# Moving the modulation column sums from ones-matmuls to TensorE transposes plus a VectorE row reduction, with a new sum and take schedule and new use of the `tps` banks

A Trainium2 kernel in raw Bass, reviewed for correctness before it was run.

## The reference

~~~python
import math
import jax, jax.numpy as jnp
from jax import lax
import numpy as np
D_MODEL = 2048
BATCH = 1
SEQ = 256
DEPTH = 2
D_MIX = D_MODEL
HEAD_DIM = 128
N_HEADS_A = 8
N_HEADS_B = 8
D_A = N_HEADS_A * HEAD_DIM
D_B = N_HEADS_B * HEAD_DIM
IDX_HEADS = 16
IDX_DIM = 64
TOPK_MAX = 256
Q_BLOCK = 128
RET_CHUNK = 128
N_BUCKETS = 32
MAX_EXACT = 16
MAX_DISTANCE = 128
ROPE_BASE = 10000.0
EPS = 1e-6
IN_SIZES = (D_A, HEAD_DIM, HEAD_DIM, D_A, IDX_HEADS * IDX_DIM, IDX_DIM, IDX_HEADS, D_B, D_B, D_B, D_B)
N_IN = 2 * D_A + 2 * HEAD_DIM + IDX_HEADS * IDX_DIM + IDX_DIM + IDX_HEADS + 4 * D_B
def rmsnorm(x, g):
    xf = x.astype(jnp.float32)
    y = xf * lax.rsqrt(jnp.mean(xf * xf, axis=-1, keepdims=True) + EPS)
    return (y * g.astype(jnp.float32)).astype(x.dtype)
def head_groupnorm(x, g):
    xf = x.astype(jnp.float32)
    mu = jnp.mean(xf, axis=-1, keepdims=True)
    var = jnp.mean(jnp.square(xf - mu), axis=-1, keepdims=True)
    y = (xf - mu) * lax.rsqrt(var + EPS)
    B, S, H, D = x.shape
    return (y.reshape(B, S, H * D) * g.astype(jnp.float32)).astype(x.dtype)
def rotary(x, pos):
    half = x.shape[-1] // 2
    inv = ROPE_BASE ** (-jnp.arange(half, dtype=jnp.float32) / half)
    ang = pos.astype(jnp.float32)[..., None] * inv
    cos = jnp.cos(ang)[:, :, None, :]
    sin = jnp.sin(ang)[:, :, None, :]
    xf = x.astype(jnp.float32)
    x1, x2 = xf[..., :half], xf[..., half:]
    return jnp.concatenate([x1 * cos - x2 * sin, x1 * sin + x2 * cos], axis=-1).astype(x.dtype)
def t5_bucket(rel):
    rel = jnp.maximum(rel, 0)
    relf = jnp.maximum(rel, 1).astype(jnp.float32)
    large = MAX_EXACT + (jnp.log(relf / MAX_EXACT) / math.log(MAX_DISTANCE / MAX_EXACT)
                         * (N_BUCKETS - MAX_EXACT)).astype(jnp.int32)
    large = jnp.minimum(large, N_BUCKETS - 1)
    return jnp.where(rel < MAX_EXACT, rel, large)
def sparse_attention(q, k, v, q_idx, k_idx, w_idx, pos, rel_bias):
    B, S, H, Dh = q.shape
    n_blk = S // Q_BLOCK
    top_k = min(TOPK_MAX, S // 4)
    scale = HEAD_DIM ** -0.5
    key_pos = jnp.arange(S)
    def block(xs):
        qb, qib, wb, pb, start = xs
        t = start + jnp.arange(Q_BLOCK)
        dots = jnp.einsum('bqhd,bsd->bqhs', qib, k_idx).astype(jnp.float32)
        I = jnp.einsum('bqh,bqhs->bqs', wb.astype(jnp.float32), jax.nn.relu(dots))
        causal = key_pos[None, :] <= t[:, None]
        I = jnp.where(causal[None], I, -jnp.inf)
        _, sel = lax.top_k(I, top_k)
        valid = sel <= t[None, :, None]
        ks = jax.vmap(lambda kb, ib: kb[ib])(k, sel)
        vs = jax.vmap(lambda vb, ib: vb[ib])(v, sel)
        ps = jax.vmap(lambda pb_, ib: pb_[ib])(pos, sel)
        bias = rel_bias[t5_bucket(pb[:, :, None] - ps)]
        bias = jnp.moveaxis(bias, -1, 2).astype(jnp.float32)
        logits = jnp.einsum('bqhd,bqkd->bqhk', qb, ks).astype(jnp.float32) * scale + bias
        logits = jnp.where(valid[:, :, None, :], logits, -jnp.inf)
        p = jax.nn.softmax(logits, axis=-1).astype(v.dtype)
        return jnp.einsum('bqhk,bqkd->bqhd', p, vs)
    def to_blocks(a):
        return a.reshape((B, n_blk, Q_BLOCK) + a.shape[2:]).swapaxes(0, 1)
    xs = (to_blocks(q), to_blocks(q_idx), to_blocks(w_idx), to_blocks(pos),
          jnp.arange(n_blk) * Q_BLOCK)
    out = lax.map(block, xs)
    return out.swapaxes(0, 1).reshape(B, S, H, Dh)
def retention(q, k, v):
    B, S, H, D = q.shape
    C = RET_CHUNK
    nC = S // C
    log_g = jnp.log1p(-jnp.exp2(-5.0 - jnp.arange(H, dtype=jnp.float32)))
    i = jnp.arange(C, dtype=jnp.float32)
    diff = i[:, None] - i[None, :]
    dmask = jnp.where(diff >= 0, jnp.exp(log_g[:, None, None] * jnp.maximum(diff, 0.0)), 0.0)
    qc = q.astype(jnp.float32).reshape(B, nC, C, H, D)
    kc = k.astype(jnp.float32).reshape(B, nC, C, H, D)
    vc = v.astype(jnp.float32).reshape(B, nC, C, H, D)
    s_in = jnp.einsum('bnihd,bnjhd->bnhij', qc, kc) * dmask
    intra = jnp.einsum('bnhij,bnjhd->bnihd', s_in, vc)
    zeta = jnp.exp(log_g[None, :] * (C - 1.0 - i)[:, None])
    u = jnp.einsum('bnjhd,bnjhe->bnhde', kc * zeta[None, None, :, :, None], vc)
    g_chunk = jnp.exp(log_g * C)[None, :, None, None]
    def step(R, u_n):
        return g_chunk * R + u_n, R
    _, R_prev = lax.scan(step, jnp.zeros((B, H, D, D), jnp.float32), u.swapaxes(0, 1))
    R_prev = R_prev.swapaxes(0, 1)
    xi = jnp.exp(log_g[None, :] * (i + 1.0)[:, None])
    cross = jnp.einsum('bnihd,bnhde->bnihe', qc, R_prev) * xi[None, None, :, :, None]
    return (intra + cross).reshape(B, S, H, D)
def first_inputs(seed: int = 0) -> dict:
    key = jax.random.key(seed)
    ks = jax.random.split(key, 12)
    f32 = jnp.float32
    x = jax.random.normal(ks[0], (BATCH, SEQ, D_MODEL), f32)
    c = jax.random.normal(ks[1], (BATCH, D_MODEL), f32)
    positions = jnp.broadcast_to(jnp.arange(SEQ, dtype=jnp.int32)[None, :], (BATCH, SEQ))
    rel_bias = 0.5 * jax.random.normal(ks[2], (N_BUCKETS, N_HEADS_A), f32)
    norm_gain = 1.0 + 0.05 * jax.random.normal(ks[3], (DEPTH, D_MODEL), f32)
    w_mod = 0.5 * D_MODEL ** -0.5 * jax.random.normal(ks[4], (DEPTH, D_MODEL, 3 * D_MODEL), f32)
    b_mod = 0.02 * jax.random.normal(ks[5], (DEPTH, 3 * D_MODEL), f32)
    w_in = D_MODEL ** -0.5 * jax.random.normal(ks[6], (DEPTH, D_MODEL, N_IN), f32)
    q_norm_gain = 1.0 + 0.05 * jax.random.normal(ks[7], (DEPTH, HEAD_DIM), f32)
    k_norm_gain = 1.0 + 0.05 * jax.random.normal(ks[8], (DEPTH, HEAD_DIM), f32)
    ret_norm_gain = 1.0 + 0.05 * jax.random.normal(ks[9], (DEPTH, D_B), f32)
    w_out = D_MIX ** -0.5 * jax.random.normal(ks[10], (DEPTH, D_MIX, D_MODEL), f32)
    return {"x": x, "c": c, "positions": positions, "rel_bias": rel_bias,
            "norm_gain": norm_gain, "w_mod": w_mod, "b_mod": b_mod, "w_in": w_in,
            "q_norm_gain": q_norm_gain, "k_norm_gain": k_norm_gain,
            "ret_norm_gain": ret_norm_gain, "w_out": w_out}
def first_block(x, c, positions, rel_bias, norm_gain, w_mod, b_mod, w_in,
              q_norm_gain, k_norm_gain, ret_norm_gain, w_out):
    B, S, _ = x.shape
    split_points = [int(p) for p in np.cumsum(IN_SIZES)[:-1]]
    c_act = jax.nn.silu(c)
    for l in range(DEPTH):
        mod = c_act @ w_mod[l] + b_mod[l]
        shift, scale, gate = jnp.split(mod, 3, axis=-1)
        h = rmsnorm(x, norm_gain[l]) * (1.0 + scale[:, None, :]) + shift[:, None, :]
        proj = h @ w_in[l]
        q_a, k_a, v_a, g_a, q_i, k_i, w_i, q_b, k_b, v_b, g_b = jnp.split(proj, split_points, axis=-1)
        q_a = rmsnorm(q_a.reshape(B, S, N_HEADS_A, HEAD_DIM), q_norm_gain[l])
        k_a = rmsnorm(k_a, k_norm_gain[l])
        att = sparse_attention(q_a, k_a, v_a, q_i.reshape(B, S, IDX_HEADS, IDX_DIM), k_i, w_i,
                               positions, rel_bias)
        y_a = att.reshape(B, S, D_A) * jax.nn.silu(g_a)
        q_b = rotary(q_b.reshape(B, S, N_HEADS_B, HEAD_DIM), positions)
        k_b = rotary(k_b.reshape(B, S, N_HEADS_B, HEAD_DIM), positions) * (HEAD_DIM ** -0.5)
        ret = retention(q_b, k_b, v_b.reshape(B, S, N_HEADS_B, HEAD_DIM))
        y_b = head_groupnorm(ret, ret_norm_gain[l]).astype(x.dtype) * jax.nn.silu(g_b)
        y = jnp.concatenate([y_a, y_b], axis=-1) @ w_out[l]
        x = x + gate[:, None, :] * y
    return x
DEPTH_2 = 1
PLE_DIM = 256
D_CONV = D_MODEL // 2
CONV_K = 3
D_REC = D_MODEL // 2
HG_HEAD_DIM = 128
HG_HEADS = D_REC // HG_HEAD_DIM
HG_VDIM = D_REC // HG_HEADS
CHUNK = 64
LB_FLOOR = 1e-30
IN_SPLITS = [D_CONV, D_CONV, D_CONV, D_CONV,
             D_REC, D_REC, D_REC, D_REC,
             D_MODEL, D_MODEL]
IN_COLS = sum(IN_SPLITS)
def rmsnorm_2(x, g):
    xf = x.astype(jnp.float32)
    y = xf * lax.rsqrt(jnp.mean(xf * xf, axis=-1, keepdims=True) + EPS)
    return (y * g.astype(jnp.float32)).astype(x.dtype)
def causal_dwconv3(u, w):
    up = jnp.pad(u, ((0, 0), (CONV_K - 1, 0), (0, 0)))
    s = u.shape[1]
    return up[:, 0:s] * w[0] + up[:, 1:s + 1] * w[1] + up[:, 2:s + 2] * w[2]
def hgrn2_chunked(q, k, v, log_f):
    bn, sn, h, kd = q.shape
    vd = v.shape[-1]
    n = sn // CHUNK
    def to_chunks(t):
        return t.reshape(bn, n, CHUNK, h, t.shape[-1]).transpose(1, 0, 3, 2, 4)
    qc, kc, vc, fc = to_chunks(q), to_chunks(k), to_chunks(v), to_chunks(log_f)
    causal = jnp.tril(jnp.ones((CHUNK, CHUNK), dtype=bool))[:, :, None]
    causal_f = causal.astype(jnp.float32)
    def step(state, inp):
        qn, kn, vn, fn = inp
        b = jnp.cumsum(fn, axis=2)
        inter = jnp.einsum('bhtk,bhkv->bhtv', qn * jnp.exp(b), state)
        diff = b[:, :, :, None, :] - b[:, :, None, :, :]
        decay = jnp.exp(jnp.where(causal, diff, 0.0)) * causal_f
        a = jnp.einsum('bhtk,bhtsk,bhsk->bhts', qn, decay, kn)
        o = inter + jnp.einsum('bhts,bhsv->bhtv', a, vn)
        b_last = b[:, :, -1:, :]
        state = (jnp.exp(b_last[:, :, 0, :])[..., None] * state
                 + jnp.einsum('bhsk,bhsv->bhkv', kn * jnp.exp(b_last - b), vn))
        return state, o
    s0 = jnp.zeros((bn, h, kd, vd), jnp.float32)
    _, o = lax.scan(step, s0, (qc, kc, vc, fc))
    return o.transpose(1, 0, 3, 2, 4).reshape(bn, sn, h, vd)
def second_inputs(seed: int = 0) -> dict:
    key = jax.random.key(seed)
    ks = jax.random.split(key, 16)
    f32 = jnp.float32
    nrm = lambda k, shp: jax.random.normal(k, shp, f32)
    return {
        "x": nrm(ks[0], (BATCH, SEQ, D_MODEL)),
        "p": nrm(ks[1], (DEPTH_2, BATCH, SEQ, PLE_DIM)),
        "norm_mix_g": 1.0 + 0.02 * nrm(ks[2], (DEPTH_2, D_MODEL)),
        "w_in": nrm(ks[3], (DEPTH_2, D_MODEL, IN_COLS)) * D_MODEL ** -0.5,
        "conv_w": nrm(ks[4], (DEPTH_2, CONV_K, D_CONV)) * CONV_K ** -0.5,
        "lb_param": 0.1 * nrm(ks[5], (DEPTH_2, D_REC)),
        "hg_norm_g": 1.0 + 0.02 * nrm(ks[6], (DEPTH_2, D_REC)),
        "w_a_out": nrm(ks[7], (DEPTH_2, D_CONV, D_MODEL)) * D_CONV ** -0.5,
        "w_b_out": nrm(ks[8], (DEPTH_2, D_REC, D_MODEL)) * D_REC ** -0.5,
        "w_o": nrm(ks[9], (DEPTH_2, D_MODEL, D_MODEL)) * D_MODEL ** -0.5,
        "ple_norm_g": 1.0 + 0.02 * nrm(ks[10], (DEPTH_2, D_MODEL)),
        "w_ple_gate": nrm(ks[11], (DEPTH_2, D_MODEL, D_MODEL)) * D_MODEL ** -0.5,
        "w_ple_proj": nrm(ks[12], (DEPTH_2, PLE_DIM, D_MODEL)) * PLE_DIM ** -0.5,
        "final_norm_g": 1.0 + 0.02 * nrm(ks[13], (D_MODEL,)),
    }
def second_block(x, p, norm_mix_g, w_in, conv_w, lb_param, hg_norm_g, w_a_out, w_b_out,
              w_o, ple_norm_g, w_ple_gate, w_ple_proj, final_norm_g):
    dt = x.dtype
    bn, sn, _ = x.shape
    lb_sm = jax.nn.softmax(lb_param.astype(jnp.float32), axis=0)
    lb_all = jnp.cumsum(lb_sm, axis=0) - lb_sm[0]
    split_idx = [int(s) for s in np.cumsum(IN_SPLITS)[:-1]]
    for i in range(DEPTH_2):
        h = rmsnorm_2(x, norm_mix_g[i])
        u = h @ w_in[i]
        c_g, b_g, xa, za, q, fl, iv, og, ga, gb = jnp.split(u, split_idx, axis=-1)
        ya = b_g * causal_dwconv3(c_g * xa, conv_w[i]) * jax.nn.silu(za)
        lb = jnp.clip(lb_all[i], 0.0, 1.0 - 1e-6)
        flf = fl.astype(jnp.float32)
        log_f = jnp.logaddexp(jnp.log(jnp.maximum(lb, LB_FLOOR)),
                              jnp.log1p(-lb) + jax.nn.log_sigmoid(flf))
        kk = (1.0 - lb) * jax.nn.sigmoid(-flf)
        hshape = (bn, sn, HG_HEADS, HG_HEAD_DIM)
        o = hgrn2_chunked(jax.nn.silu(q.astype(jnp.float32)).reshape(hshape),
                          kk.reshape(hshape),
                          iv.astype(jnp.float32).reshape(bn, sn, HG_HEADS, HG_VDIM),
                          log_f.reshape(hshape))
        o = o * lax.rsqrt(jnp.mean(o * o, axis=-1, keepdims=True) + EPS)
        o = o.reshape(bn, sn, D_REC) * hg_norm_g[i].astype(jnp.float32)
        yb = o.astype(dt) * jax.nn.silu(og)
        m = jax.nn.sigmoid(ga) * (ya @ w_a_out[i]) + jax.nn.sigmoid(gb) * (yb @ w_b_out[i])
        x = x + m @ w_o[i]
        gate = jax.nn.sigmoid(rmsnorm_2(x, ple_norm_g[i]) @ w_ple_gate[i])
        x = x + gate * (p[i] @ w_ple_proj[i])
    return rmsnorm_2(x, final_norm_g)
def setup_inputs(seed=0):
    out = dict(first_inputs(seed))
    for name, value in second_inputs(seed + 1).items():
        if name != "x":
            out[name + "_2"] = value
    return out
def reference(
    x, c, positions, rel_bias, norm_gain, w_mod, b_mod, w_in, q_norm_gain, k_norm_gain,
    ret_norm_gain, w_out, p_2, norm_mix_g_2, w_in_2, conv_w_2, lb_param_2, hg_norm_g_2,
    w_a_out_2, w_b_out_2, w_o_2, ple_norm_g_2, w_ple_gate_2, w_ple_proj_2, final_norm_g_2,
):
    x = first_block(
        x, c, positions, rel_bias, norm_gain, w_mod, b_mod, w_in, q_norm_gain, k_norm_gain,
        ret_norm_gain, w_out,
    )
    return second_block(
        x, p_2, norm_mix_g_2, w_in_2, conv_w_2, lb_param_2, hg_norm_g_2, w_a_out_2, w_b_out_2,
        w_o_2, ple_norm_g_2, w_ple_gate_2, w_ple_proj_2, final_norm_g_2,
    )
_drawn_inputs = setup_inputs
def setup_inputs(seed=0):
    import zlib
    import numpy as np
    out = dict(_drawn_inputs(seed))
    spreads = {}
    factors = {'q_norm_gain': 8.0,
     'k_norm_gain': 8.0,
     'ret_norm_gain': 4.968,
     'norm_mix_g_2': 4.236,
     'hg_norm_g_2': 64.0,
     'ple_norm_g_2': 64.0,
     'final_norm_g_2': 7.743,
     'p_2': 8.0,
     'w_ple_gate_2': 8.0,
     'w_ple_proj_2': 8.0}
    for name, (base, spread) in spreads.items():
        noise = np.random.default_rng([zlib.crc32(name.encode()), seed]).standard_normal(out[name].shape)
        drawn = base * np.exp(spread * noise) if base else spread * noise
        out[name] = __import__('jax').numpy.asarray(drawn.astype(out[name].dtype))
    for name, factor in factors.items():
        out[name] = (out[name] * factor).astype(out[name].dtype)
    return out
~~~

## The kernel before

This version passed the check below.

Parts that the change does not touch are left out, as marked.

~~~python
from contextlib import ExitStack, contextmanager
import math
import numpy as np
import concourse.bass as bass
from concourse import mybir
F32 = mybir.dt.float32
F32R = mybir.dt.float32r
BF16 = mybir.dt.bfloat16
I32 = mybir.dt.int32
U8 = mybir.dt.uint8
ALU = mybir.AluOpType
ACT = mybir.ActivationFunctionType
AX = mybir.AxisListType.X
ds = bass.ds
P = 128
D = 2048
S = 256
M = S // P
KT = D // P
DEPTH = 2
HD = 128
NH = 8
DA = NH * HD
IH, ID = 16, 64
TOPK = min(256, S // 4)
NB = 32
EXACT, MAXD = 16, 128
EPS = 1e-6
SCALE = HD ** -0.5
CH = 512
QA = 0
KA = QA + DA
VA = KA + HD
GA = VA + HD
QI = GA + DA
KI = QI + IH * ID
WI = KI + ID
QB = WI + IH
KB = QB + DA
VB = KB + DA
GB = VB + DA
N_IN = GB + DA
NCH = N_IN // CH
TAIL = N_IN - NCH * CH
IN2 = 6 * D
C_ID = 0
C_MASK = C_ID + P
C_INV = C_MASK + 2 * P
C_QG = C_INV + HD // 2
C_KG = C_QG + M * NH
C_NB = C_KG + M * NH
C_EPS = C_NB + 1
C_HPI = C_EPS + 1
C_PW = C_HPI + 1
C_SEL = C_PW + 2
C_TH = C_SEL + 2
C_N = C_TH + NB - EXACT - 1
# ... lines 58 to 64 left out
LEVELS = 7
KPG = P // NB
CHUNKS = [6, 5, 4, 3, 2, 1, 0, 7, 8, 9, 10, 11, 12, 13]
FULL = (1, 3, 5, 7)
PIECES = [{3: FULL, 4: FULL, 5: FULL, 6: (1, 3), 7: (7,), 8: FULL, 9: FULL, 10: FULL, 11: FULL, 12: (1, 5, 7), 13: (3, 7),
           15: (1, 3), 16: FULL, 17: FULL, 18: (1, 3)},
          {1: (3, 7), 2: (1, 3, 7), 3: (1, 3, 7), 4: (1, 5), 5: (1, 5), 6: (1, 3), 8: (1, 3)}]
FRONT = 3
SLOTS = 8 + FRONT
MOD_AT = (0, 2, 3, 5, 6, 7, 9, 10)
W_AT = (1, 4, 8)
RAW = 4
SPL = 4
TURNS = {p + 1: p for p in range(8)}
MOD_AFTER = {2: 2, 6: 3, 9: 4, 12: 5, 16: 6, 20: 7}
LAYER = NCH + 1 + 4 + 4
# ... lines 81 to 129 left out
def build(nc, x, c, positions, rel_bias, norm_gain, w_mod, b_mod, w_in, q_norm_gain, k_norm_gain, ret_norm_gain,
# ... lines 131 to 133 left out
    with ctx:
        def sb(name, shape, dt=F32):
            return ctx.enter_context(nc.sbuf_tensor(name, shape, dt))
        def sem(name):
            return ctx.enter_context(nc.semaphore(name))
# ... lines 139 to 236 left out
        acc = ctx.enter_context(nc.psum_tensor("acc", [P, 2, M, CH], F32))
        tps = ctx.enter_context(nc.psum_tensor("tps", [P, 2, CH], F32))
        sps = ctx.enter_context(nc.psum_tensor("sps", [P, 2, CH], F32))
# ... lines 240 to 243 left out
        gates = nc.dram_tensor("gates", (DEPTH * KT, P), F32, kind="Internal").ap()
        embedded = nc.dram_tensor("embedded", (S, D), F32, kind="Internal").ap()
# ... lines 246 to 414 left out
        REC, GATES = 4096, 8192
        W2_PARTS = [(REC, 2), (REC + 1024, 4), (REC + 3072, 2), (GATES, 8)]
        CG, BG, XA, ZA = 0, 1024, 2048, 3072
        CONV_PAIRS = [(CG, BG), (XA, ZA), (CG + CH, XA + CH), (BG + CH, ZA + CH)]
        def slots_of_chunks():
            plan, item, piece = [{}, {}], 0, 8 * 4
            for l in range(DEPTH):
                for k in range(0 if l else FRONT, NCH + 5):
                    rows, mods = [], {}
                    for j in range(4):
                        rows.append(item % RAW)
                        item += 1
                        if 2 * j + 1 in PIECES[l].get(k, ()):
                            mods[2 * j + 1] = piece // 8, piece % 8, item % RAW
                            item, piece = item + 1, piece + 1
                    plan[l][k] = rows, mods
                assert item % RAW == 0 and piece % 8 == 0
            return plan
        PLAN = slots_of_chunks()
        SUM_AT, TAKE_AT = {}, {}
        for l in range(DEPTH):
            for k in range(0 if l else FRONT, NCH + 5):
                for x, (n, q, slot) in PLAN[l][k][1].items():
                    if q == 7:
                        SUM_AT[n], TAKE_AT[n] = (l, k, 7), (l, k + 1, 3)
                        if 8 <= k < 11:
                            at = k if x == 1 else k + 1
                            SUM_AT[n], TAKE_AT[n] = (l, at, 1), (l, at, 5)
                        if k == 11:
                            SUM_AT[n], TAKE_AT[n] = (l, k + 1, 2), (l, k + 1, 6)
                        if (l, k) == (0, 12):
                            SUM_AT[n], TAKE_AT[n] = (l, k, 2), (l, k, 6)
                        if k == 13:
                            SUM_AT[n], TAKE_AT[n] = (l, k + 2, 7), (l, k + 3, 3)
                        if k == 18:
                            SUM_AT[n], TAKE_AT[n] = (l, k, 5), None
        SUMS, TAKES = ({v: n for n, v in d.items() if v} for d in (SUM_AT, TAKE_AT))
        def home(n):
            return (macc_h if n in (5, 6, 7, 11) else macc)[:, n % 2, :, :]
        block = ctx.enter_context(nc.Block())
        @block.sync
        def _(sp):
            free = Seen(sp, raw_read)
            def slot_free(t):
                if t >= RAW:
                    modulation, count = first_slots[t - RAW]
                    if modulation:
                        sp.wait_ge(mod_read, count)
                    else:
                        sp.wait_ge(raw_read, count)
            def mod_pair(i, j):
                slot = mod_t(i, j) % RAW
                slot_free(mod_t(i, j))
                for b in range(2):
                    sp.dma_start(raw[:, slot, :, :].rearrange("p (k a) n -> p k a n", a=2)[:, :, b, :],
# ... lines 470 to 478 left out
            sp.dma_start(xres[:, :, :], x_rows).then_inc(s_x, 16)
            sp.dma_start(vcol[0:96, 0:P], b_mod.rearrange("l (k p) -> (l k) p", p=P)).then_inc(s_vec, 16)
            sp.dma_start(vcol[96:128, 0:P], norm_gain.rearrange("l (k p) -> (l k) p", p=P)).then_inc(s_vec, 16)
            for name, ap in (("norm_mix_g_2", norm_mix_g_2), ("hg_norm_g_2", hg_norm_g_2), ("ple_norm_g_2", ple_norm_g_2),
                             ("lb_param_2", lb_param_2), ("ret_norm_gain", ret_norm_gain),
# ... lines 484 to 487 left out
            for j in range(2, RAW):
                mod_pair(0, j)
            def pieces(src, col, n, width=CH, kts=4):
                for j in range(RAW):
                    sp.wait_ge(raw_read, free.next(2))
                    sp.dma_start(raw[:, j, 0:kts, 0:width], src(j, col, width)).then_inc(raw_landed[j], 16)
            def land_pair(slot, src):
                sp.wait_ge(raw_read, free.next(2))
                sp.dma_start(raw[:, slot, :, :].rearrange("p (k a) n -> p k (a n)", a=2), src).then_inc(raw_landed[slot], 16)
            def land(slot, src, width=CH):
                sp.wait_ge(raw_read, free.next(2))
                sp.dma_start(raw[:, slot, :, 0:width], src).then_inc(raw_landed[slot], 16)
            def first_weights(i, g):
                slot = w_t(i, g) % RAW
# ... lines 502 to 554 left out
        def _(pe):
# ... lines 556 to 564 left out
            def layer_pair(p):
# ... lines 566 to 569 left out
                for e in range(2):
                    for m in range(M):
                        o, col = e * S + m * P, (2 * p + e) * P
                        tr = pe.transpose(tps[:, p % 2, o:o + P], xl[:, m, col:col + P], ident)
                    tr.then_inc(turned, 1)
            def layer_ready(x):
                if x < 6:
                    layer_pair(x + 2)
                if x < 8:
                    t_lo.skip(2)
                    pe.wait_ge(turn_lo, t_lo.ahead(2))
            def gemm(turns, halves, group, width=CH, side=None, side_per=None, at=None,
                     ready=None, reads=1, by_rows=False):
                assert turns == 1 or not at
                base = taken.n % 2
                def last_by_rows(n):
                    buf = (n // group + base) % 2
                    for m in range(M):
                        for x, (slot, kts) in enumerate(halves[n:]):
# ... lines 589 to 597 left out
                            if m == 1:
                                mm.then_inc(split_used, 1)
                        if m == 0:
                            mm.then_inc(first_rows, 1)
                def body(t, first):
                    for x, (slot, kts) in enumerate(halves):
# ... lines 604 to 609 left out
                            ready(x)
                        if x % group == 0:
                            pe.wait_ge(acc_taken, taken.next())
                        pe.wait_ge(raw_read, lo.next(reads))
                        for u, kt in enumerate(kts):
                            for m in range(M):
                                hi_m, lo_m = (a[:, kt, m * P:(m + 1) * P] for a in (ht_hi, ht_lo))
                                start, stop = x % group == 0 and u == 0, x % group == group - 1 and u == len(kts) - 1
                                o = acc[:, buf, m, 0:width]
                                pe.matmul(o, hi_m, w_hi[:, slot, u, 0:width], start=start, stop=False)
                                pe.matmul(o, hi_m, w_lo[:, slot, u, 0:width], start=False, stop=False)
                                mm = pe.matmul(o, lo_m, w_hi[:, slot, u, 0:width], start=False, stop=stop)
                        mm.then_inc(split_used, 1)
                        if at:
                            l, k = at[0], at[1] + x // 8
                            if x % 8 in PLAN[l][k][1]:
                                lo.skip(2)
                            if (l, k, x % 8) in SUMS:
                                n = SUMS[l, k, x % 8]
                                if 8 <= k < 12:
                                    pe.wait_ge(qt_ready, qtr.ahead(2))
                                if k == 12:
                                    pe.wait_ge(rqt_ready, rq.ahead(2))
                                mod_sums(home(n))
                        if side:
                            side(t, x, first)
                per = {taken: len(halves) // group, lo: len(halves)}
                if turns == 1:
                    body(0, True)
                elif side:
                    body(0, True)
                    with loop(pe, turns - 1, {**per, **(side_per or {})}) as i:
                        body(i + 1, False)
                else:
                    with loop(pe, turns, per) as i:
                        body(i, False)
            def chunk_halves(n):
                return [(h % SPL, (2 * h, 2 * h + 1)) for h in range(8)] * n
            early = [0]
            def early_pair(p, source, wait):
                if p == 0:
                    early[0] = t_lo.n
                wait(p)
                for e in range(2):
                    pe.wait_ge(turn_lo, t_lo.ahead(0))
                    for m in range(M):
                        o = e * S + m * P
                        tr = pe.transpose(tps[:, p % 2, o:o + P], source(2 * p + e, m), ident)
                tr.then_inc(turned, 2)
                t_lo.skip(2)
            def early_side(at, source, wait):
                def side(t, x, first):
                    if at < x <= at + 6:
                        early_pair(x - at - 1, source, wait)
                return side
            def late_side(source, wait):
                def side(t, x, first):
                    if x == 3 or x == 4:
                        early_pair(x + 3, source, wait)
                return side
            def early_ready(x):
                if x < 8:
                    pe.wait_ge(turn_lo, early[0] + 2 * x + 4)
            def x_columns(k, m):
                return xres[:, m, k * P:(k + 1) * P]
            pe.wait_ge(s_const, 16)
            pe.wait_ge(s_c, 16)
            pe.transpose(tps[:, 0, P:P + KT], xn[0:KT, 0, 0, :], ident[0:KT, 0:KT]).then_inc(vec_turned, 1)
            m_taken = Seen(pe, mod_taken)
            m_ready = Seen(pe, mod_ready)
            def mod_sums(src):
                pe.wait_ge(mod_taken, m_taken.next())
                m_taken.skip(1)
                pe.wait_ge(mod_ready, m_ready.next())
                for e in range(2):
                    for j in range(4):
                        mm = pe.matmul(tps[:, 1, 4 * e + j:4 * e + j + 1], src[:, e, j * P:(j + 1) * P], ones,
                                       start=True, stop=True)
                mm.then_inc(mod_summed, 2)
            def spread_keys(n):
                if n >= 4:
                    pe.wait_ge(onehot_ready, n - 3)
                w, g0 = (S, 2 * n) if n < 16 else (P, 4 * (n - 16))
                b_t = bucket_b[:, 0:S] if n < 16 else bucket_b[:, S:S + P]
                for e in range(CH // w):
                    at = P * (g0 + e)
                    mm = pe.matmul(key_cols(n)[:, e * w:(e + 1) * w], key_pick[:, at:at + P], b_t, start=True, stop=True)
                mm.then_inc(keys_spread, 1)
            def look_up(n):
                if n % 4 == 0 and n >= 8:
                    pe.wait_ge(bias_ready, n // 4 - 1)
                pe.wait_ge(onehot_ready, n + 1)
                w = S if n < 16 else P
                for e in range(CH // w):
                    for m in range(w // P):
                        c = (n % 4 * (CH // w) + e) * KPG * NH + m * S
                        for b in range(3):
                            mm = pe.matmul(bias_cols(n)[:, c:c + KPG * NH], onehot[:, n % 4, e * w + m * P:e * w + (m + 1) * P],
                                           rb_parts[:, b, :], start=b == 0, stop=b == 2)
                mm.then_inc(onehot_used, 1)
            def mod_slot(i, j):
                t = mod_t(i, j)
                if j == 0:
                    pe.wait_ge(mod_taken, 1 + 2 * i)
                pe.wait_ge(raw_landed[t % RAW], landed_start(t))
                for u in range(2):
                    c_col = v2("c", 2 * j + u).broadcast_to([P, 32])
                    for b in range(2):
                        g = 32 * (2 * b + u)
                        mm = pe.matmul(tps[g:g + 32, 1, :], c_col, raw[:, t % RAW, 2 * u + b, :], start=j == 0, stop=j == 7)
                mm.then_inc(mod_read, 1)
            def mod_slots(i, first, count):
                for j in range(first, first + count):
                    mod_slot(i, j)
            def pair_sums():
                m_taken.skip(2)
                pe.wait_ge(mod_ready, m_ready.next())
                for j in range(4):
                    mm = pe.matmul(tps[:, 1, 2 * j:2 * j + 2], mrows[:, j * P:(j + 1) * P], picks, start=True, stop=True)
                mm.then_inc(mod_summed, 2)
            def turn_rows(k):
                pe.wait_ge(xs_ready, M * (k // 4 + 1))
                if k:
                    pe.wait_ge(xt_ready, k // 2)
                for e in range(2):
                    for m in range(M):
                        o = e * S + m * P
                        tr = pe.transpose(tps[:, 0, o:o + P], xs[:, m, (k + e) * P:(k + e + 1) * P], ident)
                tr.then_inc(xt_turned, 1)
            def quarter_half(i, g, h):
                if g == 0:
                    t_lo.skip(2)
                    pe.wait_ge(turn_lo, t_lo.ahead(2))
                pe.wait_ge(raw_read, lo.next())
                slot = (2 * FRONT * i + 2 * g + h) % SPL
                for u in range(2):
                    kt = 4 * i + 2 * h + u
                    for m in range(M):
# ... lines 748 to 751 left out
                        mm = pe.matmul(o, lo_m, w_hi[:, slot, u, :], start=False, stop=kt == KT - 1)
                mm.then_inc(split_used, 1)
            pe.wait_ge(pick_ready, 1)
            for j in range(NB - EXACT - 1):
# ... lines 756 to 766 left out
            for j in range(24):
# ... lines 768 to 772 left out
                if j == 14:
                    pe.wait_ge(s_vec, 16 * 10)
                    pe.transpose(tps[:, 0, 0:P], vcol[:, 0:P], ident)
                    pe.transpose(tps[:, 0, P:P + NV2], xn[0:NV2, 0, 0, :], ident[0:NV2, 0:NV2]).then_inc(vec_turned, 1)
                if j == 18:
                    pe.wait_ge(vec_ready, 2)
# ... lines 779 to 810 left out
            def index_queries(g):
                for b in range(2):
                    for m in range(M):
                        o = QI + (2 * g + b) * P
                        tr = pe.transpose(tps[:, 0, b * S + m * P:b * S + (m + 1) * P], proj[:, m, o:o + P], ident)
                tr.then_inc(qi_turned, 1)
            def index_dots(b):
                for e in range(2):
# ... lines 819 to 823 left out
            def index_start(t, x, first):
                if x == 12:
                    pe.wait_ge(acc_taken, taken.ahead(1))
                    pe.wait_ge(k_ready, kr.next())
                    for m in range(M):
                        tr = pe.transpose(tps[:, 0, m * P:(m + 1) * P], xn[:, 0, m, :], ident)
                    tr.then_inc(k_turned, 1)
                if x == 14:
                    pe.wait_ge(kt_ready, ktt.next())
                    index_queries(0)
            def index(t, x, first):
                if x % 2 == 0:
                    k = x // 2
                    if k % 2 == 0:
                        pe.wait_ge(qit_ready, qit.next())
                    index_dots(k % 2)
                    if k % 2 and k < 7:
                        index_queries(k // 2 + 1)
            def gate_columns(l):
                pe.wait_ge(mod_taken, 1 + 12 * (l + 1))
                pe.transpose(tps[0:KT, 0, 0:P], modc[:, l * 48 + 32:l * 48 + 48], ident).then_inc(gate_turned, 1)
            def gate_and_keys(l, x):
                if x == 10:
                    pe.wait_ge(k_ready, kr.next())
                    for m in range(M):
                        tr = pe.transpose(tps[:, 0, S + m * P:S + (m + 1) * P], xn[:, 1, m, :], ident)
                    tr.then_inc(k_turned, 1)
            def heads(t, x, first):
                if first and x == 0:
                    pe.wait_ge(kt_ready, ktt.next())
                    pe.wait_ge(mod_taken, m_taken.ahead(1))
                if x % 8 == 5:
                    pe.wait_ge(mod_taken, m_taken.ahead(1))
                if t == 2 and x == 3:
                    gate_columns(l)
                if t == 2 and x == 5:
                    pe.wait_ge(gate_rows, gt.next())
                for b in range(2):
                    if x % 8 == 0:
                        pe.wait_ge(qn_ready, qn.next())
                        for m in range(M):
                            tr = pe.transpose(tps[:, b, m * P:(m + 1) * P], xn[:, b, m, :], ident)
                        tr.then_inc(qn_turned, 1)
                    if x % 8 == 2:
                        pe.wait_ge(qt_ready, qtr.next())
# ... lines 869 to 872 left out
                    if x % 8 == 5:
                        pe.wait_ge(probs_ready, prb.next())
                        for n in range(3):
                            tr = pe.transpose(tps[:, b, n * P:(n + 1) * P], lg[:, b, n * P:(n + 1) * P], ident)
                        tr.then_inc(probs_turned, 1)
                    if x % 8 == 7:
                        pe.wait_ge(pt_ready, ptr.next())
# ... lines 880 to 884 left out
            def retention(l, u):
# ... lines 886 to 896 left out
                if u < 16 and n == 0:
                    pe.wait_ge(mod_taken, m_taken.ahead(1))
                for b in range(2):
                    h = 2 * p + b
                    if u < 16 and n == 0:
                        pe.wait_ge(rot_done, rd.next())
                        for w, col in enumerate((QB, KB)):
                            for m in range(M):
                                tr = pe.transpose(tps[:, b, w * S + m * P:w * S + (m + 1) * P],
                                                  proj[:, m, col + h * HD:col + (h + 1) * HD], ident)
                        tr.then_inc(rqk_turned, 1)
                    if u < 16 and n == 2:
                        if p == 0:
                            pe.wait_ge(y_ready, yr.ahead(2))
                        pe.wait_ge(rqt_ready, rq.next())
                        pe.wait_ge(ret_taken, rt.next())
# ... lines 913 to 915 left out
            def gated_outputs(l):
                def wait(p):
                    if p == 0:
                        pe.wait_ge(y_ready, yr.ahead(2))
                    if p >= NH // 2:
                        pe.wait_ge(yg_ready, NH // 2 * (l - 1) + p + 1)
# ... lines 922 to 931 left out
            def embedding_turned(t, x, first):
                if x == 11:
                    pe.wait_ge(p_landed, 16)
                    for k in range(2):
                        for m in range(M):
                            o = k * S + m * P
                            tr = pe.transpose(tps[:, 0, o:o + P], p_in[:, m, k * P:(k + 1) * P], ident)
                    tr.then_inc(p_turned, 1)
            def next_layer(t, x, first):
                if x == 2:
                    pe.wait_ge(mod_taken, m_taken.ahead(1))
                    layer_pair(0)
                    layer_pair(1)
            for l in range(DEPTH):
                if l:
                    pe.wait_ge(mod_taken, m_taken.ahead(1))
                    gemm(1, chunk_halves(2), 8, at=(l, 0), ready=layer_ready)
                if l:
# ... lines 950 to 958 left out
                if l == 0:
                    gemm(1, chunk_halves(2), 8, at=(l, 15), ready=early_ready,
                         side=late_side(output_columns, gated_outputs(l)))
                    gemm(1, chunk_halves(2), 8, at=(l, 17), side=embedding_turned)
                    pe.wait_ge(p_lo, 1)
                    gemm(1, [(j, (4, 5)) for j in range(4)], 1, reads=2, side=next_layer)
                else:
# ... lines 966 to 972 left out
            def hgrn_scores(w):
# ... lines 974 to 989 left out
                for lv in range(3):
                    h = 64 >> lv
                    for m, c0 in enumerate(at):
                        for s0 in range(0, P, 2 * h):
                            for s in range(s0, s0 + h, 32):
                                n, t = min(h, 32), slice(s0 + h, s0 + 2 * h)
                                mm = pe.matmul(region[m][0][s:s + n, t], wk[:, lv, c0 + s:c0 + s + n],
                                               wk[:, lv, c0 + t.start:c0 + t.stop], start=True, stop=True)
                mm.then_inc(hg_a, 1)
            def hgrn_out(g):
                pe.wait_ge(hg_at, hat_r.next())
# ... lines 1001 to 1005 left out
            def hgrn(t, x, first):
                g, n, c = 2 * t + x // 8, x % 8, x // 8
                begin = first and x < 8
                if n == 1:
                    pe.wait_ge(hg_in, hin.next())
                    for b in range(2):
                        for m in range(M):
                            tr = pe.transpose(tps[:, 0, b * S + m * P:b * S + (m + 1) * P], xn[:, b, m, :], ident)
                    tr.then_inc(hg_turned, 1)
                if n == 4 and not begin:
                    pe.wait_ge(hg_sig, hsig.next())
# ... lines 1017 to 1025 left out
            def conv_turn(b, u=True, gate=True):
                pe.wait_ge(cv_in, cin.next())
                pe.wait_ge(cv_y, cy.next())
                for m in range(M):
                    if u:
                        tr = pe.transpose(tps[:, b, m * P:(m + 1) * P], xn[:, b, m, :], ident)
                    if gate:
                        tr = pe.transpose(tps[:, b, S + m * P:S + (m + 1) * P], lgc[:, b, m, :], ident)
                tr.then_inc(cv_turned, 1)
            def conv_first(t, x, first):
                if x in (2, 5, 8, 11):
                    conv_turn((x - 2) // 3 % 2)
            def conv_second(t, x, first):
                if x in (2, 3, 5, 6):
                    conv_turn((2, 3, 5, 6).index(x) % 2, gate=False)
                if 10 <= x < 14:
                    if x == 10:
                        pe.wait_ge(hg_y, 1 + NH)
                    for b in range(2):
                        col = 3072 + (2 * (x - 10) + b) * P
                        pe.wait_ge(cv_y, cy.ahead(1 + b))
                        pe.wait_ge(turn_lo, t_lo.next())
                        for m in range(M):
                            tr = pe.transpose(tps[:, b, m * P:(m + 1) * P], proj[:, m, col:col + P], ident)
                        tr.then_inc(turned, 1)
            def outputs_ready(x):
                if x < 4:
# ... lines 1053 to 1609 left out
        def _(dve):
# ... lines 1611 to 1626 left out
            def split(turns, nh, group, width=CH, halves=2, evac=None, side=None, side_per=None, at=None,
# ... lines 1628 to 1634 left out
                def body(t, first):
                    for x in range(nh):
# ... lines 1637 to 1639 left out
                            rows, mods = PLAN[here[0]][here[1]]
                            j = rows[x % 8 // 2]
                        pair = turning.get(x) if turning and first else None
                        if pair in (1, 5, 7):
                            layer_scaled(pair, scales)
                        dve.wait_ge(hi_ready, hi.next())
                        dve.tensor_tensor(w_lo[:, x % SPL, :, 0:width],
                                          raw[:, j, 2 * (x % halves):2 * (x % halves) + 2, 0:width],
                                          w_hi[:, x % SPL, :, 0:width].bitcast(F32), ALU.subtract)\
                           .then_inc(raw_read, 2 // halves)
                        own.skip(2 // halves)
                        if pair is not None:
                            if pair == 3:
                                layer_scaled(pair, scales)
                            layer_low(pair)
                        if x % halves == 0:
                            m_land[j].skip(16)
                        if at and here in TAKES:
                            mod_take(TAKES[here])
                        if at and x % 8 in mods:
                            n, q, slot = mods[x % 8]
                            mod_piece(n, q, slot)
                        if evac and x % group == min(3, group - 1) and not (first and x < group):
                            g = x // group - 1
                            take(t * gb + g, (g + base) % 2)
                        if first and prior and x == prior_at:
                            last, n, size = prior
                            dve.wait_ge(split_used, results.next(size))
                            last(n, 1 - base)
                        if side:
                            side(t, x, first)
                body(0, True)
                if turns > 1:
                    per = {hi: nh, results: nh if evac else 0, **(side_per or {})}
                    if evac in owners:
                        per.update(owners[evac])
                    per.update({s: 16 * nh // (RAW * halves) for s in m_land})
# ... lines 1677 to 1743 left out
            own = Seen(dve, raw_read, 8)
            def mod_piece(n, q, slot):
                to = home(n)
                if q == 0:
                    dve.wait_ge(mod_summed, max(2 + 8, 2 * n))
                dve.wait_ge(raw_landed[slot], m_land[slot].next(16))
                for u in range(2):
                    src, c_col = raw[:, slot, 2 * u:2 * u + 2, :], v2("c", 2 * q + u)
                    if q == 0 and u == 0:
                        r = dve.tensor_scalar(to, src, c_col, None, ALU.mult)
                    else:
                        dve.wait_ge(raw_read, own.ahead(0))
                        r = dve.scalar_tensor_tensor(to, src, c_col, to, ALU.mult, ALU.add)
                    r.then_inc(raw_read, 1)
                    own.skip(1)
                if q == 7:
                    dve.wait_ge(raw_read, own.ahead(0))
                    dve.sem_inc(mod_ready, 1)
            def mod_take(n):
                dve.wait_ge(mod_summed, m_sum.next(2))
                dve.tensor_tensor(modc[:, 8 * n:8 * n + 8], tps[:, 1, 0:8], vcol[:, V1["b_mod"][0] + 8 * n:V1["b_mod"][0] + 8 * n + 8],
                                  ALU.add).then_inc(mod_taken, 2)
            root, accs = Seen(dve, root_ready), Seen(dve, acc_taken, 2)
            sqr = Seen(dve, squares_ready)
            def row_sum():
                dve.wait_ge(squares_ready, sqr.next(8))
                dve.tensor_reduce(st[:, 0:2], st[:, 56:64].rearrange("p (m g) -> p m g", m=M), AX, ALU.add)\
                   .then_inc(row_summed, 1)
            def row_inverse():
                dve.wait_ge(root_ready, root.next())
                dve.reciprocal(st[:, 22:24], st[:, 2:4]).then_inc(rstd_ready, 1)
            def row_scale():
                row_sum()
                row_inverse()
            def row_steps(x):
                if x == 9:
                    row_sum()
                if x == 10:
                    row_inverse()
            def angles():
# ... lines 1784 to 1808 left out
            def columns(i):
                at = slice(4 * i, 4 * i + 4)
                dve.wait_ge(mod_summed, m_sum.next(2))
                dve.tensor_tensor(modc_pairs[:, :, at], tps[:, 1, 0:8].rearrange("p (k a) -> p a k", a=2), b_pairs[:, :, at],
                                  ALU.add).then_inc(mod_taken, 2)
                dve.wait_ge(mod_taken, 1 + 2 * (i + 1))
                dve.scalar_tensor_tensor(acol[:, at], modc[:, KT + 4 * i:KT + 4 * i + 4], 1.0,
                                         v1("norm_gain", 4 * i, 4), ALU.add, ALU.mult).then_inc(columns_ready, 1)
            def rows_out(i):
                dve.wait_ge(mod_summed, m_free.next(2))
                dve.wait_ge(mod_read, 8 * (i + 1))
                dve.tensor_copy(mrows, tps[:, 1, :]).then_inc(mod_ready, 1)
            def tiles_low(k):
                dve.wait_ge(turn_hi, t_hi.next(2))
# ... lines 1823 to 1863 left out
                    for h in range(2):
                        if i or g or h:
                            low_halves(i, g, h)
            results.skip(8 * FRONT)
            groups[0] += FRONT
            rl, sc, lbr, prb, ho = (Seen(dve, s) for s in (relu_ready, scores_ready, lb_ready, probs_ready, heads_out))
            du, rsr, rtk, rrt = Seen(dve, dots_used, 1), Seen(dve, rs_ready), Seen(dve, ret_taken, 2), Seen(dve, ret_root)
            gar, mbr = Seen(dve, ga_ready), Seen(dve, idx_causal)
            mbd = Seen(dve, mb_ready)
            mtk = Seen(dve, mod_taken, 1)
            mtk.skip(8)
            def gains_of_layer(l):
                dve.wait_ge(mod_taken, mtk.next(12))
                dve.scalar_tensor_tensor(acol[:, l * KT:(l + 1) * KT], modc[:, l * 48 + KT:l * 48 + 2 * KT], 1.0,
                                         v1("norm_gain", l * KT, KT), ALU.add, ALU.mult).then_inc(scale_ready, 1)
                dve.wait_ge(scale_ready, l)
            def gains_of_second(t, x, first):
                if x == 1:
                    mod_take(9)
                    gains_of_layer(1)
            def rows_by_scale(c):
                if c == 0:
                    dve.wait_ge(rstd_ready, 4)
                dve.tensor_scalar(xl[:, 1, c * CH:(c + 1) * CH], xres[:, 1, c * CH:(c + 1) * CH], st[:, 23:24], None,
                                  ALU.mult).then_inc(rows_scaled[1], 1)
            def layer_rows(t, x, first):
                if first and x < 2:
                    rows_by_scale(2 + x)
            for l in range(DEPTH):
                if l:
                    split(1, 4, 1, halves=1, side=gains_of_second, prior=(last_rows, 3, 8), prior_at=2)
                    row_scale()
                    rows_by_scale(0)
                    rows_by_scale(1)
                def index_sum(k):
                    for e in range(2):
                        dve.wait_ge(relu_ready, rl.next())
# ... lines 1901 to 1917 left out
                def norms_and_selection(t, x, first):
                    if x == 0 or x == 2:
                        index_sum(6 + x // 2)
                    if x == 2:
                        dve.wait_ge(dots_used, du.ahead(1))
                        dve.sem_inc(idx_ready, 1)
                    if x == 4:
# ... lines 1925 to 2057 left out
                def embedding_tiles(t, x, first):
                    if x == 15:
                        dve.wait_ge(p_hi, 1)
                        dve.tensor_tensor(pt_lo, tps[:, 0, :].rearrange("p (k t) -> p k t", t=S), pt_hi.bitcast(F32),
                                          ALU.subtract).then_inc(p_lo, 1)
                if l == 0:
                    split(1, 16, 8, evac=gated_rows, at=(l, 15), side=outputs_turned, flush=False)
# ... lines 2065 to 2397 left out
_INS = ["x", "c", "positions", "rel_bias", "norm_gain", "w_mod", "b_mod", "w_in", "q_norm_gain", "k_norm_gain",
        "ret_norm_gain", "w_out", "p_2", "norm_mix_g_2", "w_in_2", "conv_w_2", "lb_param_2", "hg_norm_g_2",
        "w_a_out_2", "w_b_out_2", "w_o_2", "ple_norm_g_2", "w_ple_gate_2", "w_ple_proj_2", "final_norm_g_2"]
def kernel(**inputs):
# ... lines 2402 to 2406 left out
    for name, a in [(n, np.ascontiguousarray(inputs[n])) for n in _INS] + [("consts", consts), ("levels", levels)]:
        arrays["in_" + name] = a
        args.append(nc.dram_tensor("in_" + name, a.shape, mybir.dt.from_np(a.dtype), kind="ExternalInput").ap())
    out = nc.dram_tensor("out_0", (1, S, D), F32, kind="ExternalOutput").ap()
# ... lines 2411 to 2414 left out
~~~

## The change

Each modulation group leaves a per-partition partial sum in `home(n)`, and the 128 partitions must be added to give eight columns of `modc`. The old code did this with 128-row matmuls against `ones`. The new code transposes the 128x128 blocks into PSUM and lets VectorE reduce each block along its free dimension, then add the bias. Where both `tps` banks are free, a group goes through in one step. Where the indexer or another user holds bank 0, it goes in two halves through bank 1, and the schedule tables now carry the parts.

~~~diff
--- before.py
+++ after.py
@@ -430,26 +430,23 @@
                     plan[l][k] = rows, mods
                 assert item % RAW == 0 and piece % 8 == 0
             return plan
         PLAN = slots_of_chunks()
-        SUM_AT, TAKE_AT = {}, {}
+        SUMS, TAKES = {}, {}
         for l in range(DEPTH):
             for k in range(0 if l else FRONT, NCH + 5):
                 for x, (n, q, slot) in PLAN[l][k][1].items():
                     if q == 7:
-                        SUM_AT[n], TAKE_AT[n] = (l, k, 7), (l, k + 1, 3)
                         if 8 <= k < 11:
                             at = k if x == 1 else k + 1
-                            SUM_AT[n], TAKE_AT[n] = (l, at, 1), (l, at, 5)
-                        if k == 11:
-                            SUM_AT[n], TAKE_AT[n] = (l, k + 1, 2), (l, k + 1, 6)
-                        if (l, k) == (0, 12):
-                            SUM_AT[n], TAKE_AT[n] = (l, k, 2), (l, k, 6)
-                        if k == 13:
-                            SUM_AT[n], TAKE_AT[n] = (l, k + 2, 7), (l, k + 3, 3)
-                        if k == 18:
-                            SUM_AT[n], TAKE_AT[n] = (l, k, 5), None
-        SUMS, TAKES = ({v: n for n, v in d.items() if v} for d in (SUM_AT, TAKE_AT))
+                            SUMS[l, at, 1], TAKES[l, at, 5] = (n, (0, 1)), (n, (0, 1))
+                        elif k == 11 or k == 12:
+                            SUMS[l, 12, 2], TAKES[l, 12, 6] = (n, (0, 1)), (n, (0, 1))
+                        elif k == 18:
+                            SUMS[l, k, 6] = n, (0, 1)
+                        else:
+                            SUMS[l, k, 7], TAKES[l, k + 1, 3] = (n, (0,)), (n, (0,))
+                            SUMS[l, k + 1, 2], TAKES[l, k + 1, 6] = (n, (1,)), (n, (1,))
         def home(n):
             return (macc_h if n in (5, 6, 7, 11) else macc)[:, n % 2, :, :]
         block = ctx.enter_context(nc.Block())
         @block.sync
@@ -624,14 +621,16 @@
                             l, k = at[0], at[1] + x // 8
                             if x % 8 in PLAN[l][k][1]:
                                 lo.skip(2)
                             if (l, k, x % 8) in SUMS:
-                                n = SUMS[l, k, x % 8]
+                                n, parts = SUMS[l, k, x % 8]
                                 if 8 <= k < 12:
                                     pe.wait_ge(qt_ready, qtr.ahead(2))
                                 if k == 12:
                                     pe.wait_ge(rqt_ready, rq.ahead(2))
-                                mod_sums(home(n))
+                                if k == 18:
+                                    pe.wait_ge(p_lo, 1)
+                                mod_columns(home(n), parts)
                         if side:
                             side(t, x, first)
                 per = {taken: len(halves) // group, lo: len(halves)}
                 if turns == 1:
@@ -676,17 +675,18 @@
             pe.wait_ge(s_c, 16)
             pe.transpose(tps[:, 0, P:P + KT], xn[0:KT, 0, 0, :], ident[0:KT, 0:KT]).then_inc(vec_turned, 1)
             m_taken = Seen(pe, mod_taken)
             m_ready = Seen(pe, mod_ready)
-            def mod_sums(src):
+            def mod_columns(src, parts):
                 pe.wait_ge(mod_taken, m_taken.next())
-                m_taken.skip(1)
-                pe.wait_ge(mod_ready, m_ready.next())
-                for e in range(2):
+                m_taken.skip(len(parts) - 1)
+                if 0 in parts:
+                    pe.wait_ge(mod_ready, m_ready.next())
+                for e in parts:
+                    b = e if len(parts) == 2 else 1
                     for j in range(4):
-                        mm = pe.matmul(tps[:, 1, 4 * e + j:4 * e + j + 1], src[:, e, j * P:(j + 1) * P], ones,
-                                       start=True, stop=True)
-                mm.then_inc(mod_summed, 2)
+                        tr = pe.transpose(tps[:, b, j * P:(j + 1) * P], src[:, e, j * P:(j + 1) * P], ident)
+                tr.then_inc(mod_summed, len(parts))
             def spread_keys(n):
                 if n >= 4:
                     pe.wait_ge(onehot_ready, n - 3)
                 w, g0 = (S, 2 * n) if n < 16 else (P, 4 * (n - 16))
@@ -840,8 +840,9 @@
                     if k % 2 and k < 7:
                         index_queries(k // 2 + 1)
             def gate_columns(l):
                 pe.wait_ge(mod_taken, 1 + 12 * (l + 1))
+                pe.wait_ge(mod_taken, m_taken.ahead(1))
                 pe.transpose(tps[0:KT, 0, 0:P], modc[:, l * 48 + 32:l * 48 + 48], ident).then_inc(gate_turned, 1)
             def gate_and_keys(l, x):
                 if x == 10:
                     pe.wait_ge(k_ready, kr.next())
@@ -1654,9 +1655,9 @@
                             layer_low(pair)
                         if x % halves == 0:
                             m_land[j].skip(16)
                         if at and here in TAKES:
-                            mod_take(TAKES[here])
+                            mod_take(*TAKES[here])
                         if at and x % 8 in mods:
                             n, q, slot = mods[x % 8]
                             mod_piece(n, q, slot)
                         if evac and x % group == min(3, group - 1) and not (first and x < group):
@@ -1758,12 +1759,15 @@
                     own.skip(1)
                 if q == 7:
                     dve.wait_ge(raw_read, own.ahead(0))
                     dve.sem_inc(mod_ready, 1)
-            def mod_take(n):
-                dve.wait_ge(mod_summed, m_sum.next(2))
-                dve.tensor_tensor(modc[:, 8 * n:8 * n + 8], tps[:, 1, 0:8], vcol[:, V1["b_mod"][0] + 8 * n:V1["b_mod"][0] + 8 * n + 8],
-                                  ALU.add).then_inc(mod_taken, 2)
+            def mod_take(n, parts):
+                dve.wait_ge(mod_summed, m_sum.next(len(parts)))
+                at = slice(8 * n + 4 * parts[0], 8 * n + 4 * (parts[-1] + 1))
+                src = tps[:, :, :] if len(parts) == 2 else tps[:, 1:2, :]
+                link(dve.tensor_reduce(modc[:, at], src.rearrange("p b (j q) -> p (b j) q", q=P), AX, ALU.add))
+                dve.tensor_tensor(modc[:, at], modc[:, at], v1("b_mod", at.start, at.stop - at.start), ALU.add)\
+                   .then_inc(mod_taken, len(parts))
             root, accs = Seen(dve, root_ready), Seen(dve, acc_taken, 2)
             sqr = Seen(dve, squares_ready)
             def row_sum():
                 dve.wait_ge(squares_ready, sqr.next(8))
@@ -1878,9 +1882,9 @@
                                          v1("norm_gain", l * KT, KT), ALU.add, ALU.mult).then_inc(scale_ready, 1)
                 dve.wait_ge(scale_ready, l)
             def gains_of_second(t, x, first):
                 if x == 1:
-                    mod_take(9)
+                    mod_take(9, (0, 1))
                     gains_of_layer(1)
             def rows_by_scale(c):
                 if c == 0:
                     dve.wait_ge(rstd_ready, 4)
~~~

## The check

The check is the build for the chip, then a run in the instruction-level simulator with its race detector on. The run must end, and the outputs must be finite and agree with the reference within bounds. The ways it can end:

A. it passes
B. a data race: two accesses to the same memory (SBUF, PSUM or DRAM) that nothing orders, a PSUM bank conflict among them
C. a semaphore race: a wait that different increments can meet, or an increment or clear that is not ordered with a wait and can change what the wait sees
D. deadlock or hang: instructions wait on each other for ever, whether the build finds the cycle, the simulator stops, or the run times out
E. NaN or inf turns up in an output or on the way
F. wrong values: finite, but they differ from the reference by more than the check allows
G. a read of memory that was never written or still holds another tile's data, or an access out of bounds
H. the build refuses the kernel: no space, an operand or instruction that the hardware rules do not allow, or a check of the builder such as low-precision accumulation
I. the chip stops the program with an error

## The review, before the run

**Schedule.** The pieces with `q == 7` fall at (0,4,7), (0,8,1), (0,10,1), (0,12,1), (0,16,3), (0,18,3), (1,3,7) and (1,8,3), for n = 4 to 11.
- n = 4, 8 and 10 take the `else` arm: part 0 at (k,7), part 1 at (k+1,2), takes at (k+1,3) and (k+1,6).
- n = 5, 6, 7 and 11 use both banks, at (0,8,1), (0,10,1), (0,12,2) and (1,9,1).
- n = 9 is summed at (0,18,6) and taken by `mod_take(9, (0, 1))`.
- No keys collide, and every group has its parts taken once.

**Counts.** `m_taken` enters n = 4 at 8.
- Part 0 waits for 9. Part 1 waits for 10, which is part 0's take. The next group waits for 11.
- Each group still adds 2 to `mod_summed` and 2 to `mod_taken`. So `max(2 + 8, 2 * n)`, `1 + 12 * (l + 1)` and `mtk.next(12)` keep their meaning.
- `mod_ready` is awaited once per group, through `if 0 in parts`.

**Circular waits.**
- At (k+1,2) PE waits for DVE's take at (k+1,3). DVE's `w_lo` for half 3 reuses the slot of the previous chunk's half 7 (SPL = 4), which PE has already released. The index dots and queries of that half come after the wait, but visible consumers trail PE by four halves.
- At (0,18,6) PE waits for `p_lo`, made by DVE in half 15 of the gemm. That half needs only PE's half 11.

**Bank 0, newly written.**
- Heads, half 1: `qtr.ahead(2)` covers both q transposes over `tps[:, b, 0:256]`. Logits and head outputs appear to live in `sps`, because retention guards its scores, not its transposes, with `y_ready`. The next `tps` write, at half 5, waits for `m_taken.ahead(1)`.
- `gate_columns` writes bank 0 at half 3 of chunk 10, between n = 6's sum (half 1) and its take (half 5). The added `pe.wait_ge(mod_taken, m_taken.ahead(1))` waits for 15, exactly that take.
- (0,12,2): `rqt_ready` covers all 512 columns of each bank. Retention's next `n == 0` waits for the take.
- (0,18,6): `p_lo` closes the embedding tiles in bank 0. `next_layer` waits for 21 before `layer_pair(0)`.

**Bank 1, one part at a time.** The indexer's visible transposes use `tps[:, 0]`. Layer pairs and gated outputs were released through `turn_lo` well before. PE rewrites bank 1 only after the previous part's `mod_taken`.

**Source reuse.** `home(4)`, `home(8)` and `home(10)` are now read until (k+1,2). The next owner of `macc[:, 0]` waits on a `mod_summed` count that includes both parts. If `macc` shares storage with a later attention buffer, the window is three halves longer.

**DVE order.** The reduction goes through `link` and the bias add reads its result in place. The Trainium skill's VectorE page says program order alone does not make such a read safe, so `link` must wait as well as increment; its definition is not shown. `mod_taken` sits on the add, so it also releases the PSUM read.

**Shapes and hardware.** `"p b (j q) -> p (b j) q"` has strides 512 and 128, which merge, giving 8 or 4 output columns that match `at`. The advanced details page of the Trainium skill allows one instruction to read several PSUM banks. The transposes use fp32 `ident`, as elsewhere. The `v1` arguments are offset and count, as in `columns`.

**Numerics.** The transposes move fp32 values and the reduction adds 128 fp32 terms, so only rounding order changes.

**Least trust.** `gate_columns` at chunk 10. If the hidden gate-row copy sat before half 5 on ACT or DVE, the new wait would close a cycle. The visible pattern of consumers four halves after PE puts it at half 7, after the take.

A 75%, B 8%, C 2%, D 8%, E 1%, F 2%, G 1%, H 3%, I 0%

Forecast: A.

## The result

The version passed the check. It also gave the right result on a Trainium2 chip.

## An earlier try

An earlier version of this change failed with a data race:

~~~text
PsumBankConflict: PSUM bank conflict (core 0): PE WRITE(tps) and the earlier DVE READ(tps) both use PSUM bank 4, partitions 0-31, and nothing orders them: the earlier instruction is DVE instruction #603 and engine PE is only synchronized with DVE instructions through #601. Two engines may not access one 2048-byte PSUM bank within the same 32-partition quadrant at the same time, reads included and whether or not their bytes overlap (here partitions 0-127 on DVE and 0-127 on PE): the bank is one single-ported RAM per partition and the hardware does not arbitrate. On trn2 the NEFF runs to completion and NRT reports TRAINIUM_NC_ERROR_TYPE_PSUM_COLLISION (NRT_EXEC_COMPLETED_WITH_ERR, code 1004), a colliding read can return corrupted data and a colliding Activation or DVE write is mostly dropped; measured for every pairing of a PE write, an Activation read or write and a DVE read or write in one block, clean across quadrants and across banks. Order the two with a semaphore wait, or put them on different banks. (neuron-cc's scheduler fences such pairs, in a pass concourse does not run; Tile serializes the accesses to each PSUM bank.)
[cut]
~~~

From that version to this one:

~~~diff
--- before.py
+++ after.py
@@ -622,19 +622,19 @@
                             if x % 8 in PLAN[l][k][1]:
                                 lo.skip(2)
                             if (l, k, x % 8) in SUMS:
                                 n, parts = SUMS[l, k, x % 8]
                                 if 8 <= k < 12:
                                     pe.wait_ge(qt_ready, qtr.ahead(2))
                                 if k == 12:
                                     pe.wait_ge(rqt_ready, rq.ahead(2))
                                 if k == 18:
-                                    pe.wait_ge(p_hi, 1)
+                                    pe.wait_ge(p_lo, 1)
                                 mod_columns(home(n), parts)
                         if side:
                             side(t, x, first)
                 per = {taken: len(halves) // group, lo: len(halves)}
                 if turns == 1:
                     body(0, True)
                 elif side:
                     body(0, True)
                     with loop(pe, turns - 1, {**per, **(side_per or {})}) as i:
~~~

## Why

The earlier try decides the riskiest place. It and this version differ in one line: the wait before the sum at (0, 18, 6). There it was `pe.wait_ge(p_hi, 1)`; here it is `pe.wait_ge(p_lo, 1)`.

Group 9 goes through in one step, so `b = e if len(parts) == 2 else 1` sends its first half to bank 0 of `tps`. PE put the embedding transposes in that bank at half 11 of the same gemm. DVE reads the bank in `embedding_tiles`: it first executes `dve.wait_ge(p_hi, 1)`, then subtracts from `tps[:, 0, :]` and raises `p_lo`. So `p_hi` comes before DVE's read and cannot order it. The tool reported exactly such a pair, a PE write against an earlier DVE read. It named bank 4. `acc` fills four banks, so if PSUM is laid out in order of allocation, that is bank 0 of `tps`. Waiting for `p_lo`, which rides on the read itself, removed the failure.

That wait makes no cycle. In code order PE's waiter is at half 14 and DVE's holder is at half 15. DVE's half 15 reuses split slot 3, which PE released after half 11.

`gate_columns` writes bank 0 at half 3. If turn 2 of `heads` is chunk 10, as the sums at chunks 8 to 11 suggest, this falls between group 6's sum (half 1) and its take (half 5). The old sum used eight columns of bank 1 and could not meet it. The added `pe.wait_ge(mod_taken, m_taken.ahead(1))` asks for 15, and 9 + 2 × 3 = 15 is the count after group 6's take. Without it PE could overwrite columns that DVE has yet to reduce (not run).

In the heads chunks, `qtr.ahead(2)` holds the half-1 sum until `qt_ready` has been raised for both q transposes (what raises it is left out). At half 5 `pe.wait_ge(mod_taken, m_taken.ahead(1))` holds the probability transposes until the take. In chunk 12 `rqt_ready` comes before the sum, and retention's `n == 0` waits for the take.

A group in two halves uses bank 1 twice. Part 1 starts with `pe.wait_ge(mod_taken, m_taken.next())`, which part 0's take meets. `mod_taken` sits on the bias add, after the reduction that reads PSUM. PE at half 2 waits for DVE at half 3, and DVE there needs a split slot that PE released at the previous chunk's half 7.

Counts stay at 2 per group, through `len(parts)` on both semaphores, so `1 + 12 * (l + 1)`, `mtk.next(12)` and `max(2 + 8, 2 * n)` keep their meaning. `if 0 in parts` keeps `mod_ready` at one wait per group; waiting in both halves would have asked for a signal too many (not run).

The bias add reads what the reduction has just written, in place. The first instruction goes through `link`, whose definition is left out; the clean run indicates that it orders the pair.

The evidence does not settle which waits besides `p_lo` are strictly needed, since no other was removed in a run. It also does not show what produces `p_hi`, nor whether the change saves time.

## On a chip

The result states that this version also gave the right values on a Trainium2 chip. One right chip run does not by itself prove the bank orders: two accesses that nothing orders may simply not have overlapped in that run. The ordering therefore rests on the race detector's clean run and on the waits in the code.

## The review in hindsight

The forecast was right. The step that decided it was going through each new writer of bank 0 and naming the semaphore behind the previous reader. For the last one it says "`p_lo` closes the embedding tiles in bank 0", and it checked that DVE's half 15 "needs only PE's half 11". That is the very line an earlier try had wrong.

The place marked for least trust held. "Least trust" went to `gate_columns`, over a possible cycle, while (0,18,6) got a single sentence on ordering. That sentence was right; it did not add why `p_hi`, the nearby semaphore for the same tiles, would not do. The code shows it: `embedding_tiles` waits for `p_hi` and only then reads `tps[:, 0, :]`. Saying so would have shown the reader why the choice between the two semaphores matters here.

The review marked `link` as undefined in the lines shown, which was fair.

## What to carry to other kernels

When a change moves work into a PSUM bank it did not use before, list every earlier access to that bank on every other engine, and check that the new access is ordered after each of them. Check the next users of the bank against the new work in the same way. A semaphore value that a reader itself waits for before reading comes too early to order that read, as the earlier try with `p_hi` showed. The Trainium skill's PSUM page gives the reason to go by bank and quadrant, not by address: reads collide too, even on disjoint columns.
